# A change to a kernel

A Trainium2 kernel in Tile. Each change is traced through the code before it is run; then its result is given, and at the end why.

## The inputs

From the reference program:

~~~python
D_MODEL = 1024
BATCH = 1
SEQ = 256
DEPTH = 1
D_MIX = 512
N_BRANCH = 3
GLA_HEADS = 4
GLA_DK = 64
GLA_DV = 128
GLA_RANK = 16
GLA_TAU = 16.0
GLA_CHUNK = 64
POOL_WINDOWS = (2, 4, 8, 16)
POOL_GROUPS = 4
POOL_GC = D_MIX // POOL_GROUPS
MOBA_HEADS = 8
MOBA_DH = D_MIX // MOBA_HEADS
MOBA_BLOCK = 256
MOBA_TOPK = 3
MOBA_QBLOCK = 128
D_FF = -(-8 * D_MODEL // (3 * 256)) * 256
EPS = 1e-6
NEG = -1e30
IN_SIZES = (GLA_HEADS * GLA_DK, GLA_HEADS * GLA_DK, GLA_HEADS * GLA_DV, GLA_RANK,
            GLA_HEADS * GLA_DV, D_MIX, D_MIX, D_MIX, D_MIX, N_BRANCH * D_MODEL)
D_IN = sum(IN_SIZES)
D_FF_2 = 2816
HEAD_DIM = 64
NSA_HEADS = 8
NSA_KV_GROUPS = 2
NSA_HPG = NSA_HEADS // NSA_KV_GROUPS
CMP_BLOCK = 32
CMP_STRIDE = 16
CMP_HIDDEN = 256
SEL_BLOCK = 64
SEL_TOP_N = 16
SEL_Q_BLOCK = 64
WINDOW = 512
WIN_Q_BLOCK = 128
FOX_HEADS = 8
FOX_Q_BLOCK = 128
MEM_LEN = 256
MEM_HEADS = 4
MEM_HEAD_DIM = D_MODEL // MEM_HEADS
NUM_BUCKETS = 32
MAX_DISTANCE = 128
RMS_EPS = 1e-6
def setup_inputs(seed=0):
    out = dict(first_inputs(seed))
    for name, value in second_inputs(seed + 1).items():
        if name != "x":
            out[name + "_2"] = value
    return out
def setup_inputs(seed=0):
    import zlib
    import numpy as np
    out = dict(_drawn_inputs(seed))
    spreads = {}
    factors = {'gla_b_g': 2.933,
     'ffn1_norm_2': 8.0,
     'mix_norm_2': 8.0,
     'cmp_pos_k_2': 8.0,
     'cmp_pos_v_2': 3.42,
     'mem_q_norm_2': 8.0,
     'mem_kv_norm_2': 8.0,
     'ffn2_norm_2': 23.991,
     'final_norm_2': 8.378}
    for name, (base, spread) in spreads.items():
        noise = np.random.default_rng([zlib.crc32(name.encode()), seed]).standard_normal(out[name].shape)
        drawn = base * np.exp(spread * noise) if base else spread * noise
        out[name] = __import__('jax').numpy.asarray(drawn.astype(out[name].dtype))
    for name, factor in factors.items():
        out[name] = (out[name] * factor).astype(out[name].dtype)
    return out
~~~

## The kernel

This version passes the check below. Parts that the changes do not touch are left out, as marked.

~~~python
from contextlib import ExitStack
import numpy as np
import concourse.bacc as bacc
import concourse.bass as bass
import concourse.tile as tile
from concourse import mybir
from concourse.bass_utils import run_bass_kernel_spmd
F32 = mybir.dt.float32
F32R = mybir.dt.float32r
U32 = mybir.dt.uint32
AF = mybir.ActivationFunctionType
OP = mybir.AluOpType
AX = mybir.AxisListType
PSUM = bass.MemoryType.PSUM
T = 256
D = 1024
KD = D // 128
FF = 2816
EPS = 1e-6
NEG = -1e30
WT = 2080
WP = 520
WB = 14
HF = 6
HC = 8
GLA_SLOTS = (128, 1, 2, 4, 8, 16, 32, 64, 129)
NCMP = 15
POOL_WINDOWS = (2, 4, 8, 16)
def t5_bucket(n):
    n = np.asarray(n)
    nf = np.maximum(n, 1).astype(np.float32)
    large = 16 + (np.log(nf / np.float32(16)) / np.float32(np.log(8.0)) * np.float32(16)).astype(np.int32)
    return np.where(n < 16, np.maximum(n, 0), np.minimum(large, 31))
# ... lines 34 to 65 left out
    cols = np.concatenate([np.arange(128), np.arange(256)])[None, :]
# ... lines 67 to 92 left out
def build(nc, tc, I, out, stop=None, taps=None):
    es = ExitStack()
    with es:
        _build(nc, tc, I, out, es, stop, taps or {})
def _build(nc, tc, I, out, es, stop, taps):
    P = lambda name, bufs=1, **kw: es.enter_context(tc.tile_pool(name=name, bufs=bufs, **kw))
# ... lines 99 to 101 left out
    hp = P("h")
# ... lines 103 to 106 left out
    mm = nc.tensor.matmul
    vec, act, pool = nc.vector, nc.scalar, nc.gpsimd
    def tap(name, ap):
        if name in taps:
            nc.sync.dma_start(taps[name], ap)
    def dram2(x):
        return x[0] if len(x.shape) == 3 else x
    def bcast(x, n, off=0, parts=128):
        return bass.AP(tensor=x.tensor, offset=x.offset + off, ap=[[0, parts], [1, n]])
    ident = cp.tile([128, 128], F32, name="ident")
    half = cp.tile([128, 1], F32, name="half")
    one = cp.tile([128, 1], F32, name="one")
    vec.memset(half, -0.5)
    vec.memset(one, 1.0)
    x = xp.tile([128, 2, D], F32, name="x")
# ... lines 122 to 124 left out
    def norm_w(src, eng=nc.sync):
        t = sm.tile([128, D], F32, name="nw", tag="nw", bufs=2)
        eng.dma_start(t, bcast(src, D))
        return t
    nw0 = norm_w(I["norm_mix_pre"], nc.scalar)
    nc.scalar.dma_start(ident, I["ident"])
    def split(src, a, b, pairs=False):
        n = a * b
        raw = wp.tile([128, WT], F32, name="raw", tag="raw", bufs=3)
# ... lines 134 to 146 left out
        for a0 in range(0, a, na):
            m = na * b
            H = wp.tile([128, WP], F32R, name="wh", tag="wh", bufs=WB)
            L = wp.tile([128, WP], F32R, name="wl", tag="wl", bufs=WB)
# ... lines 151 to 163 left out
        return parts
    def wsubs(w, c0, n, K=KD, pairs=False):
        w = dram2(w)
        ks = min(K, WT // n)
        if K % ks:
            ks = K // 2
        v = w.rearrange("(k p) n -> p k n", p=128)
        return [(k0 + a0, na, H, L) for k0 in range(0, K, ks)
                for a0, na, H, L in split(v[:, k0:k0 + ks, c0:c0 + n], ks, n, pairs)]
    def mm3(ps, lh, ll, rh, rl, first, last):
        mm(ps, lh, rh, start=first, stop=False)
        mm(ps, lh, rl, start=False, stop=False)
        mm(ps, ll, rh, start=False, stop=last)
    def acc(n=512):
        return pacc.tile([128, 512], F32, name="acc", tag="acc", bufs=4)
    def tok_half(subs, n, hT, t, off=0):
        ps = acc()
        hH, hL = hT
        tot = sum(s[1] for s in subs)
        ts = slice(t * 128, t * 128 + 128)
        for k0, ks, H, L in subs:
            for k in range(ks):
                kk = k0 + k
                mm3(ps[:, :n], hH[:, kk, ts], hL[:, kk, ts], H[:, k, off:off + n], L[:, k, off:off + n],
                    kk == 0, kk == tot - 1)
        return ps
    def tok(w, c0, n, hT, evac, K=KD, subs=None):
        subs = subs or wsubs(w, c0, n, K)
        for t in range(2):
            evac(t, tok_half(subs, n, hT, t))
        return subs
    def stat(subs, sel, hT):
        ps = acc()
        hH, hL = hT
        tot = sum(s[1] for s in subs)
        for k0, ks, H, L in subs:
            for k in range(ks):
                kk = k0 + k
                mm3(ps[:, :256], sel(H[:, k]), sel(L[:, k]), hH[:, kk, :], hL[:, kk, :], kk == 0, kk == tot - 1)
        return ps[:, :256]
    def cols(j):
        return lambda w: w[:, j * 128:j * 128 + 128]
    def rsqrt(out, v):
        return pool.tensor_tensor(out, v, half.to_broadcast(list(v.shape)), op=OP.pow)
    def mean_sq(parts):
        m = sm.tile([128, 2], F32, name="ms", tag="ms", bufs=4)
        for i, p in enumerate(parts):
            sq = junk([128, 512], "sq")
            act.activation(sq, p, AF.Square, scale=1.0 / 32.0, accum_out=m[:, i:i + 1])
        return m
    def rstd_of(m, out=None):
        v = sm.tile([128, 1], F32, name="var", tag="var", bufs=4)
        vec.tensor_scalar(v, m[:, 0:1], m[:, 1:2], EPS, op0=OP.add, op1=OP.add)
        if out is None:
            out = sm.tile([128, 1], F32, name="rstd", tag="rstd", bufs=4)
        rsqrt(out, v)
        return out
    def halves(a):
        return [a[:, 0:512], a[:, 512:1024]]
    def hl_from(ps, H, L, scale=None):
        if scale is None:
            a = act.activation(H, ps, AF.Copy)
            v = vec.tensor_tensor(L, ps, H.bitcast(F32), op=OP.subtract)
        else:
            a = act.activation(H, ps, AF.Copy, scale=scale)
            v = vec.scalar_tensor_tensor(L, ps, scale, H.bitcast(F32), op0=OP.mult, op1=OP.subtract)
        return a, v
    hold = {"free": 0, "count": 0, "ins": ()}
    def hold_splits(ins, free, count):
        hold.update(free=free, count=count, ins=ins)
    def split_order(st):
        if hold["free"] > 0:
            hold["free"] -= 1
        elif hold["count"] > 0:
            hold["count"] -= 1
            for i in hold["ins"]:
                st.enter_context(tc.issue_after(i.ins))
    def tp_bank():
        return psc.tile([128, 512], F32, name="tp", tag="tp", bufs=2)
    def transposed(src, t, H, L, k0=0, scale=None):
        n = src.shape[-1] // 128
        for g in range(0, n, 4):
            tp = tp_bank()
            for k in range(4):
                last = nc.tensor.transpose(tp[:, k * 128:k * 128 + 128], src[:, (g + k) * 128:(g + k + 1) * 128],
                                           ident)
            ts = slice(t * 128, t * 128 + 128)
            hl = hl_from(tp.rearrange("p (k t) -> p k t", k=4), H[:, k0 + g:k0 + g + 4, ts],
                         L[:, k0 + g:k0 + g + 4, ts], scale)
        return last, hl
    def hT_tiles(k=KD):
        return (hp.tile([128, k, T], F32R, name="hH", tag="h8", bufs=4),
                hp.tile([128, k, T], F32R, name="hL", tag="h8", bufs=4))
    def small_T(ap, n):
        return (ap.tile([128, 4, T], F32R, name="oH", tag="oT", bufs=n),
                ap.tile([128, 4, T], F32R, name="oL", tag="oT", bufs=n))
    def junk(shape, name):
        return sm.tile(shape, F32, name=name, tag="junk", bufs=3)
    def wide(name):
        return hp.tile([128, 2, D], F32, name=name, tag="h8", bufs=4)
    def norm_half(src, nw, t, hT):
        r = rstd_of(mean_sq(halves(src)))
        y = junk([128, D], "y")
        for c, (yc, sc, wc) in enumerate(zip(halves(y), halves(src), halves(nw))):
            vec.scalar_tensor_tensor(yc, sc, r, wc, op0=OP.mult, op1=OP.mult)
            transposed(yc, t, hT[0], hT[1], k0=c * 4)
    def norm_hT(src, nw):
        hT = hT_tiles()
        for t in range(2):
            norm_half(src[:, t], nw, t, hT)
        return hT
    def scaled_hT(src, nw, free, count):
        hT = hT_tiles()
        rs = sm.tile([128, 2], F32, name="rs", tag="rs", bufs=2)
# ... lines 278 to 287 left out
    def post_norm(t, ps, nw):
        r = rstd_of(mean_sq(ps))
        y = junk([128, D], "py")
        for p, yc, xc, wc in zip(ps, halves(y), halves(x[:, t]), halves(nw)):
            vec.scalar_tensor_tensor(yc, p, r, wc, op0=OP.mult, op1=OP.mult)
            vec.tensor_tensor(xc, xc, yc, op=OP.add)
    def ffn(src, nw, wg, wu, wd, post, fill=None):
        hT, rs = scaled_hT(src, nw, HF, HC)
        KF = FF // 128
        with tc.tile_pool(name="ffn", bufs=1) as fp:
# ... lines 298 to 301 left out
            def flush():
                while late:
                    late.pop(0)()
            for c0 in range(0, FF, 512):
                n = min(512, FF - c0)
                nk = n // 128
                H = fp.tile([128, nk, T], F32R, name="pH%d" % c0)
                L = fp.tile([128, nk, T], F32R, name="pL%d" % c0)
# ... lines 310 to 312 left out
                for t in range(2):
                    ps = tok_half(sg, n, hT, t)
                    flush()
                    g = fp.tile([128, 512], F32, name="g", tag="g", bufs=4)
# ... lines 317 to 324 left out
                    def tail(g=gs[t], t=t, n=n, nk=nk, H=H, L=L):
                        tp = tp_bank()
                        for k in range(nk):
                            nc.tensor.transpose(tp[:, k * 128:k * 128 + 128], g[:, k * 128:k * 128 + 128], ident)
                        ts = slice(t * 128, t * 128 + 128)
                        hl_from(tp[:, :n].rearrange("p (k t) -> p k t", k=nk), H[:, :, ts], L[:, :, ts])
# ... lines 331 to 350 left out
    def out_proj(w, hT, post):
        ps = [[None, None], [None, None]]
        subs = [wsubs(w, c * 512, 512) for c in range(2)]
        for c in range(2):
            for t in range(2):
                ps[t][c] = tok_half(subs[c], 512, hT, t)
        for t in range(2):
            post(t, ps[t])
    def add_half(scale):
        def post(t, ps):
            for c in range(2):
                cs = slice(c * 512, c * 512 + 512)
                vec.scalar_tensor_tensor(x[:, t, cs], ps[c], scale, x[:, t, cs], op0=OP.mult, op1=OP.add)
        return post
    def heads_attn(ap, q, k, v, bias, n=8):
        o = [acc(), acc()]
        sums = ap.tile([128, 2, 8], F32, name="sums", tag="sums", bufs=2)
        for h in range(n):
            sc = psc.tile([128, 512], F32, name="sc", tag="sc", bufs=2)
# ... lines 370 to 372 left out
            s = ap.tile([128, 384], F32, name="s", tag="as", bufs=2)
            bias(h, s, sc)
            nm = ap.tile([128, 2], F32, name="nm", tag="nm", bufs=3)
# ... lines 376 to 382 left out
            pT = ap.tile([128, 384], F32, name="pT", tag="apT", bufs=2)
# ... lines 384 to 392 left out
    def log_sigmoid(ap, z, n, tag):
        m = junk([128, 2, n], "lsm")
        vec.scalar_tensor_tensor(m, z, -1.0, z, op0=OP.mult, op1=OP.min)
        act.activation(m, m, AF.Exp)
        act.activation(m, m, AF.Ln, bias=one)
        vec.scalar_tensor_tensor(m, z, 0.0, m, op0=OP.min, op1=OP.subtract)
        return m
    def gated(ap, m, th, y, first, eng):
        if first:
            vec.scalar_tensor_tensor(m, th, 1.0, y, op0=OP.add, op1=OP.mult)
        else:
            tmp = junk([128, 512], "gtmp")
            vec.scalar_tensor_tensor(tmp, th, 1.0, y, op0=OP.add, op1=OP.mult)
            return eng.tensor_tensor(m, m, tmp, op=OP.add)
    def block1_mixer():
        hT = norm_hT(x, nw0)
        w_in = I["w_in"]
        with tc.tile_pool(name="b1", bufs=1) as ap, ExitStack() as gs:
            gp = gs.enter_context(tc.tile_pool(name="b1g", bufs=1))
            lev_f = wp.tile([128, WT], F32, name="levf", tag="raw", bufs=3)[:, :9 * 128]
            nc.sync.dma_start(lev_f, I["levels"])
            lev = gp.tile([128, 9 * 128], F32R, name="lev")
            lmask = gp.tile([128, 7, 64], F32, name="lmask")
            nc.sync.dma_start(lmask, I["level_mask"].rearrange("p (l n) -> p l n", l=7))
            wg2 = gp.tile([33, 256], F32, name="wg2")
# ... lines 418 to 420 left out
            g1 = gp.tile([33, T], F32, name="g1")
            vec.memset(g1, 0.0)
            vec.memset(g1[32:33], 1.0)
            gnw = gp.tile([128, 128], F32, name="gnw")
# ... lines 425 to 431 left out
            for t in range(2):
                ps = psc.tile([128, 512], F32, name="lg", tag="tp", bufs=2)
# ... lines 434 to 436 left out
            gH = gp.tile([128, 2, 256], F32R, name="gH")
            gL = gp.tile([128, 2, 256], F32R, name="gL")
            hl_from(g, gH, gL)
            gq = gp.tile([128, 2, T], F32, name="gq")
            gk = gp.tile([128, 2, T], F32, name="gk")
# ... lines 442 to 448 left out
            gv = gp.tile([128, 2, 512], F32, name="gv")
            def ev(t, ps):
                act.activation(gv[:, t], ps, AF.Copy)
            tok(w_in, 512, 512, hT, ev)
            AT = gp.tile([128, 4, 3, 128], F32, name="AT")
            for j in range(2):
                f = wide("f").rearrange("p a (s t) -> p a s t", s=8)
                for t in range(2):
                    for c in range(2):
                        ps = psc.tile([128, 512], F32, name="dl", tag="tp", bufs=2)
# ... lines 459 to 469 left out
                for e in range(2):
                    h = 2 * j + e
                    rs = slice(e * 64, e * 64 + 64)
                    dg = psc.tile([128, 512], F32, name="dg", tag="sc", bufs=2)
# ... lines 474 to 480 left out
                    for t in range(2):
                        lp = psc.tile([128, 512], F32, name="lp", tag="sc", bufs=2)
# ... lines 483 to 492 left out
            sr = gp.tile([128, 2, 512], F32, name="sr")
            def ev(t, ps):
                th = junk([128, 512], "th")
                act.activation(th, ps, AF.Tanh, scale=0.5)
                vec.scalar_tensor_tensor(sr[:, t], th, 1.0, ps, op0=OP.add, op1=OP.mult)
                srv = sr[:, t].rearrange("p (h d) -> p h d", h=4)
                pool.tensor_tensor(srv, srv, gnw[:, None, :].to_broadcast([128, 4, 128]), op=OP.mult)
            tok(w_in, 1040, 512, hT, ev)
            oa = small_T(ap, 2)
            for t in range(2):
# ... lines 503 to 512 left out
                ss = gp.tile([128, 4], F32, name="gss", tag="gss", bufs=2)
                vec.tensor_reduce(ss, sq, axis=AX.X, op=OP.add)
                vec.tensor_scalar(ss, ss, 1.0 / 128.0, EPS, op0=OP.mult, op1=OP.add)
                r = gp.tile([128, 4], F32, name="grs", tag="grs", bufs=2)
                rsqrt(r, ss)
                ya = junk([128, 512], "ya")
                for h in range(4):
                    hs = slice(h * 128, h * 128 + 128)
                    vec.scalar_tensor_tensor(ya[:, hs], o[:, hs], r[:, h:h + 1], sr[:, t, hs], op0=OP.mult,
                                             op1=OP.mult)
                transposed(ya, t, oa[0], oa[1])
                tap("gla%d" % t, ya)
            ths = {}
            def gates(bs, c):
                for b in bs:
                    th = ap.tile([128, 2, 512], F32, name="gth%d%d" % (b, c), tag="gth", bufs=4)
                    ths[b, c] = th
                    def ev(t, ps):
                        act.activation(th[:, t], ps, AF.Tanh, scale=0.5)
                    tok(w_in, 3600 + b * D + c * 512, 512, hT, ev)
            gates([1, 0, 2], 0)
            gs.close()
            bp = gs.enter_context(tc.tile_pool(name="b1m", bufs=1))
            dist = bp.tile([128, 384], F32, name="dist")
            nc.sync.dma_start(dist, I["dist"])
            braw = wp.tile([128, WT], F32, name="band", tag="raw", bufs=3)
# ... lines 539 to 542 left out
            psl = bp.tile([128, 4], F32, name="psl")
            with nc.allow_non_contiguous_dma("small vector"):
                nc.sync.dma_start(psl, I["pool_scale"][0].rearrange("(g p) -> p g", p=128))
            u = junk([128, 2, 512], "u")
            def ev(t, ps):
                act.activation(u[:, t], ps, AF.Copy)
            tok(w_in, 1552, 512, hT, ev)
            ob = small_T(bp, 4)
            for g in range(4):
                cs = slice(g * 128, g * 128 + 128)
                ps = psc.tile([128, 512], F32, name="pl", tag="tp", bufs=2)
                mm(ps[:, 0:256], u[:, 0, cs], band[:, g, 0:256], start=True, stop=False)
# ... lines 555 to 557 left out
                ps2 = psc.tile([128, 512], F32, name="pl2", tag="tp", bufs=2)
                mm(ps2[:, 0:256], pw[:, g], pg, start=True, stop=True)
                hl_from(ps2[:, 0:256], ob[0][:, g], ob[1][:, g], psl[:, g:g + 1])
            mq = bp.tile([128, 4, T], F32, name="mq")
            mk = bp.tile([128, 4, T], F32, name="mk")
            sub = wsubs(w_in, 2064, 512)
            for j in range(4):
                ps = stat(sub, cols(j), hT)
                act.activation(mq[:, j], ps, AF.Copy, scale=0.125)
            sub = wsubs(w_in, 2576, 512)
            for j in range(4):
                ps = stat(sub, cols(j), hT)
                vec.tensor_copy(mk[:, j], ps)
            mv = bp.tile([128, 2, 512], F32, name="mv")
            def ev(t, ps):
                act.activation(mv[:, t], ps, AF.Copy)
            tok(w_in, 3088, 512, hT, ev)
            def bias(h, s, sc):
                vec.scalar_tensor_tensor(s, dist, -(2.0 ** -(h + 1)), sc[:, :384], op0=OP.mult, op1=OP.add)
            rs = lambda h: slice((h % 2) * 64, (h % 2) * 64 + 64)
            o, sums = heads_attn(bp, lambda h: mq[rs(h), h // 2], lambda h: mk[rs(h), h // 2],
                                 lambda s, h: mv[:, s, h * 64:h * 64 + 64], bias)
            rc = bp.tile([128, 2, 8], F32, name="rc")
            vec.reciprocal(rc, sums)
            oc = small_T(bp, 4)
            for t in range(2):
                ym = junk([128, 512], "ym")
# ... lines 585 to 590 left out
            def branch(b, c):
                wn, oT = (("w_branch_a", oa), ("w_branch_b", ob), ("w_branch_c", oc))[b]
                th = ths[b, c]
                def ev(t, ps):
                    last_add.append(gated(bp, mixed[:, t, c * 512:c * 512 + 512], th[:, t], ps, b == 1,
                                          vec if b == 2 else pool))
                tok(I[wn], c * 512, 512, oT, ev, K=4)
            gates([1], 1)
            branch(1, 0)
# ... lines 600 to 607 left out
            for t in range(2):
                last = transposed(mixed[:, t], t, mT[0], mT[1], scale=0.5)[0]
                tap("mixed%d" % t, mixed[:, t])
            with tc.issue_after(last.ins), tc.issue_after(last_add[-1].ins):
# ... lines 612 to 614 left out
    def block2_mixer():
        hT = norm_hT(x, norm_w(I["mix_norm_2"]))
        w = I["mix_w_in_2"]
        with tc.tile_pool(name="b2", bufs=1) as ap, ExitStack() as gs:
            with tc.tile_pool(name="b2v", bufs=1) as vp:
                mem_v(vp)
            bp = gs.enter_context(tc.tile_pool(name="b2n", bufs=1))
            sub = wsubs(w, 512, 384)
            sel = bp.tile([128, 32], F32, name="sel")
            nc.sync.dma_start(sel, I["cmp_sum"])
            X = hp.tile([128, 16, 128], F32R, name="X", tag="h8", bufs=4)
            act.activation(X.rearrange("p i (a n) -> p i a n", n=32)[:, :, :, 30:32],
                           sel[:, 0:1, None, None].to_broadcast([128, 16, 4, 2]), AF.Copy, scale=0.0)
            for j, nm in enumerate(("k", "v")):
                kv2 = bp.tile([128, 2, 128], F32, name="kv2" + nm)
                tmp = bp.tile([128, 2, 128], F32, name="kvt", tag="kvt", bufs=1)
                ps = stat(sub, cols(j), hT)
                pv = ps.rearrange("p (t r) -> p r t", r=2)
                vec.tensor_copy(kv2[0:64, 0], pv[0:64, 0])
                act.activation(tmp[0:64, 1], pv[0:64, 1], AF.Copy)
                act.activation(tmp[64:128, 0], pv[64:128, 0], AF.Copy)
                vec.tensor_copy(kv2[64:128, 1], pv[64:128, 1])
                nc.sync.dma_start(kv2[64:128, 0], tmp[0:64, 1])
                nc.sync.dma_start(kv2[0:64, 1], tmp[64:128, 0])
                pos = bp.tile([128, 16], F32, name="pos" + nm)
                with nc.allow_non_contiguous_dma("small table"):
                    nc.sync.dma_start(pos, I["cmp_pos_%s_2" % nm][0].rearrange("(i r) d -> (r d) i", r=2))
                xk = bp.tile([128, 16, 2, NCMP], F32, name="xk", tag="xk", bufs=1)
                for g in range(2):
                    src = bass.AP(tensor=kv2.tensor, offset=kv2[:, g].offset,
                                  ap=[list(kv2.ap[0]), [1, 16], [8, NCMP]])
                    vec.tensor_tensor(xk[:, :, g], src, pos[:, :, None].to_broadcast([128, 16, NCMP]), op=OP.add)
                e0 = 64 if nm == "v" else 0
                xkf = xk.rearrange("p i g c -> p i (g c)")
                act.activation(X[:, :, e0:e0 + 30], xkf, AF.Copy)
                vec.tensor_tensor(X[:, :, e0 + 32:e0 + 62], xkf, X[:, :, e0:e0 + 30].bitcast(F32), op=OP.subtract)
            ks_ = bp.tile([128, T], F32, name="ks_")
            vec.tensor_copy(ks_, stat(sub, cols(2), hT))
            qn = bp.tile([128, 4, T], F32, name="qn")
            sub = wsubs(w, 0, 512, pairs=True)
            for j in range(4):
                ps = stat(sub, cols(j), hT)
                act.activation(qn[:, j], ps, AF.Copy, scale=0.125)
            sub = wsubs(w, 896, 408)
            kw_ = bp.tile([128, T], F32, name="kw_")
            vec.tensor_copy(kw_, stat(sub, cols(1), hT))
            vsw = bp.tile([128, 2, 384], F32, name="vsw")
            gth = bp.tile([128, 2, 24], F32, name="gth")
            def ev(t, ps):
                act.activation(vsw[:, t], ps[:, 0:384], AF.Copy)
                act.activation(gth[:, t], ps[:, 384:408], AF.Tanh, scale=0.5)
            tok(w, 896, 408, hT, ev, subs=sub)
            tb = bp.tile([33, 8], F32, name="tb")
            vec.memset(tb, 1.0)
# ... lines 669 to 673 left out
            dr = dp.tile([8, 128, 384], F32, name="dr")
            db = dp.tile([8, 512], F32, name="db")
            for oh, n in ((oht, 384), (ohc, 512)):
                ps = tp_bank()
                mm(ps[0:8, :n], tb, oh, start=True, stop=True)
                rr = junk([8, 512], "rr")
                vec.tensor_copy(rr[:, :n], ps[0:8, :n])
                if n == 384:
                    nc.sync.dma_start(dr, rr[:, None, :n].to_broadcast([8, 128, n]))
                else:
                    nc.sync.dma_start(db, rr)
            Tz = wide("Tz").rearrange("p a (b n) -> p (a b) n", n=256)
# ... lines 686 to 688 left out
            for h in range(8):
                nc.sync.dma_start(bT[h * 15:h * 15 + 15],
                                    bass.AP(tensor=db.tensor, offset=db.offset + h * 512 + 1,
                                            ap=[[16, NCMP], [1, 256]]))
            flip = bp.tile([120, 120], F32, name="flip")
            nc.sync.dma_start(flip, I["cmp_flip"])
            bcm = bp.tile([128, 2, 120], F32, name="bcm")
            for t in range(2):
                ps = tp_bank()
                mm(ps[:, 0:120], bT[:, t * 128:t * 128 + 128], flip, start=True, stop=True)
                vec.tensor_copy(bcm[:, t], ps[:, 0:120])
            cmask = bp.tile([128, 2, NCMP], F32, name="cmask")
            nc.sync.dma_start(cmask, I["cmp_mask"].rearrange("p (t c) -> p t c", t=2))
            chead = bp.tile([120, 8], F32, name="chead")
            nc.sync.dma_start(chead, I["cmp_head"])
            crep = bp.tile([NCMP, 120], F32, name="crep")
            nc.sync.dma_start(crep, I["cmp_rep"])
            ths = {}
            def gate2(b, c):
                th = ap.tile([128, 2, 512], F32, name="g2th%d%d" % (b, c), tag="gth", bufs=4)
                ths[b, c] = th
                def ev(t, ps):
                    act.activation(th[:, t], ps, AF.Tanh, scale=0.5)
                tok(w, 2848 + b * D + c * 512, 512, hT, ev)
            gate2(0, 0)
            kc = bp.tile([128, NCMP], F32, name="kc")
            vc = bp.tile([NCMP, 128], F32, name="vc")
            w1 = [dram2(I["cmp_%s_w1_2" % nm]).rearrange("(i p) n -> p i n", p=128) for nm in ("k", "v")]
            hps = acc()
            for i0 in range(0, 16, 4):
                for k0, ks, H, L in split([w[:, i0:i0 + 4] for w in w1], 4, 512):
                    for k in range(ks):
                        i = i0 + k0 + k
                        mm(hps, X[:, i], H[:, k], start=i == 0, stop=False)
                        mm(hps, X[:, i], L[:, k], start=False, stop=i == 15)
            hsb = junk([128, 512], "hsb")
            act.activation(hsb, hps, AF.Copy)
            gate2(0, 1)
            for n, nm in enumerate(("k", "v")):
                hid = bp.tile([128, 2, 2, NCMP], F32, name="hid", tag="hid", bufs=2)
                w2 = bp.tile([128, 2, 64], F32, name="w2", tag="w2", bufs=1)
                nc.sync.dma_start(w2, dram2(I["cmp_%s_w2_2" % nm]).rearrange("(k p) n -> p k n", p=128))
                ps = tp_bank()
                rs = slice(n * 64, n * 64 + 64)
                for m in range(2):
                    c0 = n * 256 + m * 128
                    mm(ps[:, m * 32:m * 32 + 32], hsb[rs, c0:c0 + 128], sel[rs], start=True, stop=True)
                hx = bp.tile([128, 2, 30], F32, name="hx", tag="hx", bufs=2)
                vec.tensor_copy(hx, ps[:, 0:64].rearrange("p (m n) -> p m n", m=2)[:, :, 0:30])
                h3 = bp.tile([128, 2, 30], F32, name="h3", tag="hx3", bufs=2)
                vec.tensor_tensor(h3, hx, hx, op=OP.mult)
                vec.tensor_scalar(h3, h3, 0.044715, 1.0, op0=OP.mult, op1=OP.add)
                vec.tensor_tensor(h3, h3, hx, op=OP.mult)
                act.activation(h3, h3, AF.Tanh, scale=float(np.sqrt(2.0 / np.pi)))
                vec.tensor_scalar(hx, hx, 0.5, None, op0=OP.mult)
                vec.scalar_tensor_tensor(hid.rearrange("p m g c -> p m (g c)"), h3, 1.0, hx, op0=OP.add, op1=OP.mult)
                ps = tp_bank()
                for g in range(2):
                    for m in range(2):
                        if nm == "k":
                            mm(ps[g * 64:g * 64 + 64, 0:NCMP], w2[:, m], hid[:, m, g], start=m == 0, stop=m == 1)
                        else:
                            mm(ps[0:NCMP, g * 64:g * 64 + 64], hid[:, m, g], w2[:, m], start=m == 0, stop=m == 1)
                if nm == "k":
                    vec.tensor_copy(kc, ps[:, 0:NCMP])
                else:
                    vec.tensor_copy(vc, ps[0:NCMP, 0:128])
            ps = tp_bank()
            mm(ps[0:120, 0:128], crep, vc, start=True, stop=True)
            vrep = junk([120, 128], "vrep")
            vec.tensor_copy(vrep, ps[0:120, 0:128])
            vbd = bp.tile([120, 2, 4, 64], F32, name="vbd")
            for g in range(2):
                vec.tensor_tensor(vbd[:, g], vrep[:, None, g * 64:g * 64 + 64].to_broadcast([120, 4, 64]),
                                  chead[:, g * 4:g * 4 + 4, None].to_broadcast([120, 4, 64]), op=OP.mult)
            grow = lambda h: slice((h // 4) * 64, (h // 4) * 64 + 64)
            on = bp.tile([128, 2, 512], F32, name="on")
            h8 = lambda a: a.rearrange("p (h d) -> p h d", h=8)
            def combine(i, t, o, sums, first):
                rc = bp.tile([128, 8], F32, name="rcn", tag="rcn", bufs=2)
                vec.reciprocal(rc, sums)
                fac = bp.tile([128, 8], F32, name="fac", tag="fac", bufs=2)
                vec.scalar_tensor_tensor(fac, gth[:, t, i * 8:i * 8 + 8], 1.0, rc, op0=OP.add, op1=OP.mult)
                vec.tensor_scalar(fac, fac, 0.5, None, op0=OP.mult)
                fb = fac[:, :, None].to_broadcast([128, 8, 64])
                if first:
                    vec.tensor_tensor(h8(on[:, t]), h8(o), fb, op=OP.mult)
                else:
                    tmp = junk([128, 512], "ctmp")
                    vec.tensor_tensor(h8(tmp), h8(o), fb, op=OP.mult)
                    pool.tensor_tensor(on[:, t], on[:, t], tmp, op=OP.add)
            for t in range(2):
                ts = slice(t * 128, t * 128 + 128)
                sc = [psc.tile([128, 512], F32, name="csc", tag="sc", bufs=2) for g in range(2)]
                pc = bp.tile([128, 8, NCMP], F32, name="pc", tag="pc", bufs=2)
                for h in range(8):
                    g = h // 4
                    mm(sc[g][:, (h % 4) * 16:(h % 4) * 16 + NCMP], qn[grow(h), h % 4, ts], kc[grow(h)],
                       start=True, stop=True)
                for g in range(2):
                    vec.tensor_tensor(pc[:, g * 4:g * 4 + 4],
                                      sc[g][:, 0:64].rearrange("p (h c) -> p h c", h=4)[:, :, 0:NCMP],
                                      bcm[:, t, g * 60:g * 60 + 60].rearrange("p (h c) -> p h c", h=4), op=OP.add)
                mx = bp.tile([128, 8], F32, name="mx", tag="cmx", bufs=2)
                vec.tensor_reduce(mx, pc, axis=AX.X, op=OP.max)
                vec.tensor_tensor(pc, pc, mx[:, :, None].to_broadcast([128, 8, NCMP]), op=OP.subtract)
                act.activation(pc, pc, AF.Exp)
                sums = bp.tile([128, 8], F32, name="cs", tag="cmx", bufs=2)
                vec.tensor_reduce(sums, pc, axis=AX.X, op=OP.add)
                vec.tensor_tensor(pc, pc, cmask[:, t, None, :].to_broadcast([128, 8, NCMP]), op=OP.mult)
                tp = tp_bank()
                nc.tensor.transpose(tp[0:120, 0:128], pc.rearrange("p h c -> p (h c)"), ident)
                pcT = bp.tile([120, 128], F32, name="pcT", tag="pcT", bufs=2)
# ... lines 802 to 806 left out
            def bias(h, s, sc):
                vec.tensor_tensor(s[:, 0:128], sc[:, 0:128], Tz[:, h, 128:256], op=OP.add)
                vec.tensor_tensor(s[:, 128:384], sc[:, 128:384], Tz[:, h], op=OP.add)
            for i, (kk, v0) in enumerate(((ks_, 0), (kw_, 256))):
                o, sums = heads_attn(bp, lambda h: qn[grow(h), h % 4], lambda h: kk[grow(h)],
                                     lambda s, h: vsw[:, s, v0 + (h // 4) * 64:v0 + (h // 4) * 64 + 64], bias)
                for t in range(2):
                    combine(1 + i, t, o[t], sums[:, t], False)
            oa = small_T(ap, 4)
            for t in range(2):
                transposed(on[:, t], t, oa[0], oa[1])
                tap("nsa%d" % t, on[:, t])
            for b, c in ((1, 0), (1, 1)):
                gate2(b, c)
            gs.close()
            bp = gs.enter_context(tc.tile_pool(name="b2f", bufs=1))
            tri = bp.tile([128, 256], F32, name="tri")
            nc.sync.dma_start(tri, I["tri"])
            causal = bp.tile([128, 128], F32, name="causal")
            nc.sync.dma_start(causal, I["causal"])
            bfg = bp.tile([128, 8], F32, name="bfg")
            nc.sync.dma_start(bfg, bcast(I["mix_b_forget_2"], 8))
            qf = bp.tile([128, 4, T], F32, name="qf")
            kf = bp.tile([128, 4, T], F32, name="kf2")
            vf = bp.tile([128, 2, 512], F32, name="vf")
            fz = bp.tile([128, 2, 8], F32, name="fz")
            sub = wsubs(w, 2328 + 260, 260)
            def ev(t, ps):
                act.activation(vf[:, t, 260:512], ps[:, 0:252], AF.Copy)
                vec.tensor_tensor(fz[:, t], ps[:, 252:260], bfg, op=OP.add)
            tok(w, 0, 260, hT, ev, subs=sub)
            lf = log_sigmoid(bp, fz, 8, "f")
            cps = tp_bank()
            mm(cps[:, 0:8], tri[:, 0:128], lf[:, 0], start=True, stop=True)
            mm(cps[:, 8:16], tri[:, 128:256], lf[:, 0], start=True, stop=False)
            mm(cps[:, 8:16], tri[:, 0:128], lf[:, 1], start=False, stop=True)
            ct = bp.tile([128, 2, 8], F32, name="ct")
            vec.tensor_copy(ct, cps[:, 0:16].rearrange("p (t h) -> p t h", t=2))
            cps = tp_bank()
            mm(cps[0:8, 0:256], lf[:, 0], tri, start=True, stop=False)
            mm(cps[0:8, 128:256], lf[:, 1], tri[:, 0:128], start=False, stop=True)
            cr = bp.tile([8, 256], F32, name="cr")
            act.activation(cr, cps[0:8, 0:256], AF.Copy, scale=-1.0)
            dc = dp.tile([8, 256], F32, name="dc")
            nc.sync.dma_start(dc, cr)
            fb = bp.tile([128, 8, 384], F32, name="fb")
            nc.sync.dma_start(fb[:, :, 128:384], bass.AP(tensor=dc.tensor, offset=dc.offset,
                                                           ap=[[0, 128], [256, 8], [1, 256]]))
            cb = causal[:, None, :].to_broadcast([128, 8, 128])
            pool.tensor_tensor(fb[:, :, 0:128], fb[:, :, 128:256], cb, op=OP.add)
            pool.tensor_tensor(fb[:, :, 256:384], fb[:, :, 256:384], cb, op=OP.add)
            def ev(t, ps):
                act.activation(vf[:, t, 0:260], ps[:, 0:260], AF.Copy)
            tok(w, 2328, 260, hT, ev)
            sub = wsubs(w, 1304, 512)
            for j in range(4):
                act.activation(qf[:, j], stat(sub, cols(j), hT), AF.Copy, scale=0.125)
            sub = wsubs(w, 1816, 512)
            for j in range(4):
                vec.tensor_copy(kf[:, j], stat(sub, cols(j), hT))
            def bias(h, s, sc):
                vec.scalar_tensor_tensor(s[:, 0:128], sc[:, 0:128], ct[:, 0, h:h + 1], fb[:, h, 0:128], op0=OP.add,
                                         op1=OP.add)
                vec.scalar_tensor_tensor(s[:, 128:384], sc[:, 128:384], ct[:, 1, h:h + 1], fb[:, h, 128:384],
                                         op0=OP.add, op1=OP.add)
            rs = lambda h: slice((h % 2) * 64, (h % 2) * 64 + 64)
            o, sums = heads_attn(bp, lambda h: qf[rs(h), h // 2], lambda h: kf[rs(h), h // 2],
                                 lambda s, h: vf[:, s, h * 64:h * 64 + 64], bias)
            rc = bp.tile([128, 2, 8], F32, name="rc2")
            vec.reciprocal(rc, sums)
            ob = small_T(ap, 4)
            for t in range(2):
                ym = junk([128, 512], "ym")
                vec.tensor_tensor(h8(ym), h8(o[t]), rc[:, t, :, None].to_broadcast([128, 8, 64]), op=OP.mult)
                transposed(ym, t, ob[0], ob[1])
                tap("fox%d" % t, ym)
            mixed = wide("mixed")
            for b, (wn, oT) in enumerate((("w_up_nsa_2", oa), ("w_up_fox_2", ob))):
                for c in range(2):
                    def ev(t, ps):
                        gated(bp, mixed[:, t, c * 512:c * 512 + 512], ths[b, c][:, t], ps, b == 0, vec)
                    tok(I[wn], c * 512, 512, oT, ev, K=4)
            mT = hT_tiles()
            for t in range(2):
                transposed(mixed[:, t], t, mT[0], mT[1], scale=0.5)
            out_proj(I["mix_w_out_2"], mT, add_half(1.0))
    mkv = dp.tile([128, 2, 8, T], F32, name="mkv")
    mnT = []
    def mem_norm():
        nw = norm_w(I["mem_kv_norm_2"])
        mnT.extend(hT_tiles())
        for t in range(2):
            mt = wp.tile([128, WT], F32, name="memx", tag="raw", bufs=3)[:, :D]
            nc.sync.dma_start(mt, I["mem_2"][0, t * 128:t * 128 + 128])
            norm_half(mt, nw, t, mnT)
    def mem_k(c):
        def fill(fp):
            for u in range(2):
                sub = wsubs(I["mem_w_kv_2"], c * 512 + u * 256, 256)
                for j in range(2):
                    sp = fp.tile([128, T], F32, name="sp", tag="sp", bufs=2)
                    act.activation(sp, stat(sub, cols(j), mnT), AF.Copy)
                    nc.sync.dma_start(mkv[:, 0, c * 4 + u * 2 + j], sp)
        return fill
    def mem_v(fp):
        for u in range(4):
            def ev(t, ps):
                sp = fp.tile([128, T], F32, name="sp", tag="sp", bufs=2)
                act.activation(sp, ps[:, :T], AF.Copy)
                nc.sync.dma_start(mkv[:, 1, t * 4 + u], sp)
            tok(I["mem_w_kv_2"], D + u * 256, 256, mnT, ev)
    def mem_attn():
        with tc.tile_pool(name="mem", bufs=1) as ap:
            kv = ap.tile([128, 2, 8, T], F32, name="mkvs")
            nc.sync.dma_start(kv, mkv)
            kT = kv[:, 0]
            v = kv[:, 1].rearrange("p (t k) d -> p t (k d)", t=2)
            hT, rs = scaled_hT(x, norm_w(I["mem_q_norm_2"]), HF, HC)
            qT = ap.tile([128, 8, T], F32, name="mqT")
            for c in range(2):
                sub = wsubs(I["mem_w_q_2"], c * 512, 512)
                for j in range(4):
                    act.activation(qT[:, c * 4 + j], stat(sub, cols(j), hT), AF.Copy, scale=1.0 / 16.0)
            oT = hT_tiles()
            scs = []
            for h in range(4):
                sc = acc()
                scs.append(sc)
                for t in range(2):
                    ts = slice(t * 128, t * 128 + 128)
                    for k in range(2):
                        mm(sc[:, t * 256:t * 256 + 256], qT[:, 2 * h + k, ts], kT[:, 2 * h + k], start=k == 0,
                           stop=k == 1)
            for h in range(4):
                sums = ap.tile([128, 2], F32, name="msum", tag="msum", bufs=2)
                nm = ap.tile([128, 2], F32, name="mnm", tag="mnm", bufs=2)
                p = ap.tile([128, 2, 256], F32, name="mp", tag="mp", bufs=2)
                scv = scs[h].rearrange("p (t m) -> p t m", t=2)
                vec.tensor_reduce(nm, scv, axis=AX.X, op=OP.max, negate=True)
                vec.tensor_tensor(nm, nm, rs, op=OP.mult)
                for t in range(2):
                    act.activation(p[:, t], scv[:, t], AF.Exp, bias=nm[:, t:t + 1], scale=rs[:, t:t + 1],
                                   accum_out=sums[:, t:t + 1])
                rc = ap.tile([128, 2], F32, name="mrc", tag="mrc", bufs=2)
                vec.reciprocal(rc, sums)
                tp = tp_bank()
                tpv = tp.rearrange("p (m t) -> p m t", m=2)
                for t in range(2):
# ... lines 955 to 957 left out
                pT = ap.tile([128, 2, 256], F32, name="mpT", tag="mpT", bufs=2)
                act.activation(pT, tpv, AF.Copy)
                o = psc.tile([128, 512], F32, name="mo", tag="sc", bufs=2)
                for d in range(2):
                    cs = slice(h * 256 + d * 128, h * 256 + d * 128 + 128)
                    for m in range(2):
                        mm(o[:, d * 256:d * 256 + 256], v[:, m, cs], pT[:, m], start=m == 0, stop=m == 1)
                hl_from(o.rearrange("p (d t) -> p d t", d=2), oT[0][:, 2 * h:2 * h + 2], oT[1][:, 2 * h:2 * h + 2])
            out_proj(I["mem_w_o_2"], oT, add_half(1.0))
    def final():
        nw = norm_w(I["final_norm_2"])
        for t in range(2):
            r = rstd_of(mean_sq(halves(x[:, t])))
            y = junk([128, D], "y")
            for c, (yc, xc, wc) in enumerate(zip(halves(y), halves(x[:, t]), halves(nw))):
                vec.scalar_tensor_tensor(yc, xc, r, wc, op0=OP.mult, op1=OP.mult)
                (nc.sync if c else nc.scalar).dma_start(out[0, t * 128:t * 128 + 128, c * 512:c * 512 + 512], yc)
    def dump():
        nc.sync.dma_start(out[0].rearrange("(h p) d -> p h d", p=128), x)
# ... lines 977 to 995 left out
_INS = [
    "x", "norm_mix_pre", "w_in", "gla_w_g2", "gla_b_g", "gla_norm", "pool_w", "pool_scale", "w_branch_a",
    "w_branch_b", "w_branch_c", "w_out", "norm_mix_post", "norm_ffn_pre", "ffn_w_gate", "ffn_w_up", "ffn_w_down",
    "norm_ffn_post", "mem_2", "rel_bias_table_2", "ffn1_norm_2", "ffn1_w_gate_2", "ffn1_w_up_2", "ffn1_w_down_2",
    "mix_norm_2", "mix_w_in_2", "mix_b_forget_2", "cmp_pos_k_2", "cmp_pos_v_2", "cmp_k_w1_2", "cmp_k_w2_2",
    "cmp_v_w1_2", "cmp_v_w2_2", "w_up_nsa_2", "w_up_fox_2", "mix_w_out_2", "mem_q_norm_2", "mem_kv_norm_2",
    "mem_w_q_2", "mem_w_kv_2", "mem_w_o_2", "ffn2_norm_2", "ffn2_w_gate_2", "ffn2_w_up_2", "ffn2_w_down_2",
    "final_norm_2",
]
def kernel(**inputs):
    nc = bacc.Bacc("TRN2", target_bir_lowering=False, num_devices=1)
    arrays = {n: np.ascontiguousarray(inputs[n]) for n in _INS}
    arrays.update(shape_constants())
    I = {n: nc.dram_tensor("in_" + n, a.shape, mybir.dt.from_np(a.dtype), kind="ExternalInput").ap()
         for n, a in arrays.items()}
    out = nc.dram_tensor("out", (1, T, D), F32, kind="ExternalOutput").ap()
    with tile.TileContext(nc, schedule_with_timeline_sim=True) as tc:
        build(nc, tc, I, out)
    r = run_bass_kernel_spmd(nc, [{"in_" + n: a for n, a in arrays.items()}], core_ids=[0])
    return r.results[0]["out"]
~~~

## The check

Each version is built for the chip and then run in the instruction-level simulator with its race detector on. The run must end, and the outputs must be finite and agree with the reference within bounds. A version can fail by a data race, a semaphore race, a deadlock, NaN or inf, wrong values, a read of memory that it has not written, or a refusal by the build. The simulator fills memory that was never written with NaN and refuses most reads of bytes that still belong to an earlier tile. Tile gives a tile its slot at its first write; tiles of one tag take their slots in the order in which the code first writes them, while other ready work may be reordered; a deadlock over slots is found when the kernel is built.

## Change 1, to the kernel above

~~~diff
--- before.py
+++ after.py
@@ -704,13 +704,19 @@
             crep = bp.tile([NCMP, 120], F32, name="crep")
             nc.sync.dma_start(crep, I["cmp_rep"])
             ths = {}
-            def gate2(b, c):
-                th = ap.tile([128, 2, 512], F32, name="g2th%d%d" % (b, c), tag="gth", bufs=4)
+            def gate2(gp, b, c):
+                th = gp.tile([128, 2, 512], F32, name="g2th%d%d" % (b, c), tag="gth", bufs=2)
                 ths[b, c] = th
                 def ev(t, ps):
                     act.activation(th[:, t], ps, AF.Tanh, scale=0.5)
                 tok(w, 2848 + b * D + c * 512, 512, hT, ev)
-            gate2(0, 0)
+            gate2(ap, 0, 0)
+            qf = ap.tile([128, 4, T], F32, name="qf")
+            kf = ap.tile([128, 4, T], F32, name="kf2")
+            vf = ap.tile([128, 2, 512], F32, name="vf")
+            fz = ap.tile([128, 2, 8], F32, name="fz")
+            bfg = ap.tile([128, 8], F32, name="bfg")
+            nc.sync.dma_start(bfg, bcast(I["mix_b_forget_2"], 8))
             kc = bp.tile([128, NCMP], F32, name="kc")
             vc = bp.tile([NCMP, 128], F32, name="vc")
             w1 = [dram2(I["cmp_%s_w1_2" % nm]).rearrange("(i p) n -> p i n", p=128) for nm in ("k", "v")]
@@ -723,36 +729,43 @@
                         mm(hps, X[:, i], L[:, k], start=False, stop=i == 15)
             hsb = junk([128, 512], "hsb")
             act.activation(hsb, hps, AF.Copy)
-            gate2(0, 1)
+            def ev(t, ps):
+                act.activation(vf[:, t, 260:512], ps[:, 0:252], AF.Copy)
+                vec.tensor_tensor(fz[:, t], ps[:, 252:260], bfg, op=OP.add)
+            tok(w, 2328 + 260, 260, hT, ev)
+            w2 = bp.tile([128, 2, 2, 64], F32, name="w2")
+            hx = bp.tile([128, 4, 32], F32, name="hx")
+            h3 = bp.tile([128, 4, 32], F32, name="h3")
             for n, nm in enumerate(("k", "v")):
-                hid = bp.tile([128, 2, 2, NCMP], F32, name="hid", tag="hid", bufs=2)
-                w2 = bp.tile([128, 2, 64], F32, name="w2", tag="w2", bufs=1)
-                nc.sync.dma_start(w2, dram2(I["cmp_%s_w2_2" % nm]).rearrange("(k p) n -> p k n", p=128))
+                nc.sync.dma_start(w2[:, n], dram2(I["cmp_%s_w2_2" % nm]).rearrange("(k p) n -> p k n", p=128))
+                rs = slice(n * 64, n * 64 + 64)
                 ps = tp_bank()
-                rs = slice(n * 64, n * 64 + 64)
                 for m in range(2):
                     c0 = n * 256 + m * 128
                     mm(ps[:, m * 32:m * 32 + 32], hsb[rs, c0:c0 + 128], sel[rs], start=True, stop=True)
-                hx = bp.tile([128, 2, 30], F32, name="hx", tag="hx", bufs=2)
-                vec.tensor_copy(hx, ps[:, 0:64].rearrange("p (m n) -> p m n", m=2)[:, :, 0:30])
-                h3 = bp.tile([128, 2, 30], F32, name="h3", tag="hx3", bufs=2)
-                vec.tensor_tensor(h3, hx, hx, op=OP.mult)
-                vec.tensor_scalar(h3, h3, 0.044715, 1.0, op0=OP.mult, op1=OP.add)
-                vec.tensor_tensor(h3, h3, hx, op=OP.mult)
-                act.activation(h3, h3, AF.Tanh, scale=float(np.sqrt(2.0 / np.pi)))
-                vec.tensor_scalar(hx, hx, 0.5, None, op0=OP.mult)
-                vec.scalar_tensor_tensor(hid.rearrange("p m g c -> p m (g c)"), h3, 1.0, hx, op0=OP.add, op1=OP.mult)
-                ps = tp_bank()
-                for g in range(2):
-                    for m in range(2):
-                        if nm == "k":
-                            mm(ps[g * 64:g * 64 + 64, 0:NCMP], w2[:, m], hid[:, m, g], start=m == 0, stop=m == 1)
-                        else:
-                            mm(ps[0:NCMP, g * 64:g * 64 + 64], hid[:, m, g], w2[:, m], start=m == 0, stop=m == 1)
-                if nm == "k":
-                    vec.tensor_copy(kc, ps[:, 0:NCMP])
-                else:
-                    vec.tensor_copy(vc, ps[0:NCMP, 0:128])
+                vec.tensor_copy(hx[:, 2 * n:2 * n + 2], ps[:, 0:64].rearrange("p (m n) -> p m n", m=2))
+            vec.tensor_tensor(h3, hx, hx, op=OP.mult)
+            vec.tensor_scalar(h3, h3, 0.044715, 1.0, op0=OP.mult, op1=OP.add)
+            vec.tensor_tensor(h3, h3, hx, op=OP.mult)
+            act.activation(h3, h3, AF.Tanh, scale=float(np.sqrt(2.0 / np.pi)))
+            vec.tensor_scalar(hx, hx, 0.5, None, op0=OP.mult)
+            vec.scalar_tensor_tensor(h3, h3, 1.0, hx, op0=OP.add, op1=OP.mult)
+            gate2(ap, 0, 1)
+            ps = tp_bank()
+            for g in range(2):
+                for m in range(2):
+                    mm(ps[g * 64:g * 64 + 64, 0:NCMP], w2[:, 0, m], h3[:, m, g * NCMP:g * NCMP + NCMP],
+                       start=m == 0, stop=m == 1)
+            vec.tensor_copy(kc, ps[:, 0:NCMP])
+            ps = tp_bank()
+            for g in range(2):
+                for m in range(2):
+                    mm(ps[0:NCMP, g * 64:g * 64 + 64], h3[:, 2 + m, g * NCMP:g * NCMP + NCMP], w2[:, 1, m],
+                       start=m == 0, stop=m == 1)
+            vec.tensor_copy(vc, ps[0:NCMP, 0:128])
+            def ev(t, ps):
+                act.activation(vf[:, t, 0:260], ps[:, 0:260], AF.Copy)
+            tok(w, 2328, 260, hT, ev)
             ps = tp_bank()
             mm(ps[0:120, 0:128], crep, vc, start=True, stop=True)
             vrep = junk([120, 128], "vrep")
@@ -812,29 +825,19 @@
                                      lambda s, h: vsw[:, s, v0 + (h // 4) * 64:v0 + (h // 4) * 64 + 64], bias)
                 for t in range(2):
                     combine(1 + i, t, o[t], sums[:, t], False)
-            oa = small_T(ap, 4)
+            sub = wsubs(w, 1304, 512)
+            for j in range(4):
+                act.activation(qf[:, j], stat(sub, cols(j), hT), AF.Copy, scale=0.125)
+            oa = small_T(ap, 2)
             for t in range(2):
                 transposed(on[:, t], t, oa[0], oa[1])
                 tap("nsa%d" % t, on[:, t])
-            for b, c in ((1, 0), (1, 1)):
-                gate2(b, c)
             gs.close()
             bp = gs.enter_context(tc.tile_pool(name="b2f", bufs=1))
             tri = bp.tile([128, 256], F32, name="tri")
             nc.sync.dma_start(tri, I["tri"])
             causal = bp.tile([128, 128], F32, name="causal")
             nc.sync.dma_start(causal, I["causal"])
-            bfg = bp.tile([128, 8], F32, name="bfg")
-            nc.sync.dma_start(bfg, bcast(I["mix_b_forget_2"], 8))
-            qf = bp.tile([128, 4, T], F32, name="qf")
-            kf = bp.tile([128, 4, T], F32, name="kf2")
-            vf = bp.tile([128, 2, 512], F32, name="vf")
-            fz = bp.tile([128, 2, 8], F32, name="fz")
-            sub = wsubs(w, 2328 + 260, 260)
-            def ev(t, ps):
-                act.activation(vf[:, t, 260:512], ps[:, 0:252], AF.Copy)
-                vec.tensor_tensor(fz[:, t], ps[:, 252:260], bfg, op=OP.add)
-            tok(w, 0, 260, hT, ev, subs=sub)
             lf = log_sigmoid(bp, fz, 8, "f")
             cps = tp_bank()
             mm(cps[:, 0:8], tri[:, 0:128], lf[:, 0], start=True, stop=True)
@@ -855,12 +858,6 @@
             cb = causal[:, None, :].to_broadcast([128, 8, 128])
             pool.tensor_tensor(fb[:, :, 0:128], fb[:, :, 128:256], cb, op=OP.add)
             pool.tensor_tensor(fb[:, :, 256:384], fb[:, :, 256:384], cb, op=OP.add)
-            def ev(t, ps):
-                act.activation(vf[:, t, 0:260], ps[:, 0:260], AF.Copy)
-            tok(w, 2328, 260, hT, ev)
-            sub = wsubs(w, 1304, 512)
-            for j in range(4):
-                act.activation(qf[:, j], stat(sub, cols(j), hT), AF.Copy, scale=0.125)
             sub = wsubs(w, 1816, 512)
             for j in range(4):
                 vec.tensor_copy(kf[:, j], stat(sub, cols(j), hT))
@@ -874,7 +871,10 @@
                                  lambda s, h: vf[:, s, h * 64:h * 64 + 64], bias)
             rc = bp.tile([128, 2, 8], F32, name="rc2")
             vec.reciprocal(rc, sums)
-            ob = small_T(ap, 4)
+            for c in range(2):
+                gate2(bp, 1, c)
+            ob = hp.tile([128, 2, 4, T], F32R, name="ob", tag="h8", bufs=4)
+            ob = (ob[:, 0], ob[:, 1])
             for t in range(2):
                 ym = junk([128, 512], "ym")
                 vec.tensor_tensor(h8(ym), h8(o[t]), rc[:, t, :, None].to_broadcast([128, 8, 64]), op=OP.mult)
~~~

### Trace

1. The hunks, in order.
- Hunk 1: `gate2` takes its pool as an argument, tag `gth` goes from 4 to 2 slots; `qf`, `kf`, `vf`, `fz`, `bfg` move from pool `b2f` to `ap`.
- Hunk 2: the `tok` at column 2588 (writes `vf[:, t, 260:512]`, `fz`) moves up; `w2` becomes [128,2,2,64], `hx` and `h3` become [128,4,32], `hid` goes; the gelu runs once; `gate2(ap, 0, 1)` and the `tok` at column 2328 move. Tags `tp`, `acc`, `junk`.
- Hunk 3: the `qf` projection moves before `gs.close()`; tag `oT` goes from 4 to 2 slots; the gates of branch 1 leave.
- Hunk 4: the old `vf` and `qf` blocks are removed.
- Hunk 5: `gate2(bp, 1, c)` runs after the last attention; `ob` becomes one tile [128,2,4,256] of tag `h8` (4 slots).

2. Tags `gth` and `oT`. Do the smaller counts starve a tile? In `ap`, `gth` receives `g2th00` and `g2th01` only: 2 tiles, 2 slots. In `b2f` it receives `g2th10` and `g2th11`: again 2 and 2. `small_T(ap, 2)` is called once, for `oa`, giving `oH` and `oL`; `ob` has left the tag. No tile waits for a slot in either tag.

3. Tag `h8`, the tightest count. `hT` holds 2 slots. Its last readers are now the matmuls of `gate2(bp, 1, 1)`. `X` is last read by the `hps` matmuls, `Tz` by the earlier `bias`, both before `gs.close()`. The first writes then come in the order `ob`, `mixed`, `mT[0]`, `mT[1]`. At the write of `ob`: `hT` 2 + `ob` = 3. At `mixed`: at most 4. `mT[0]` and `mT[1]` need the two `hT` slots. Does the release of `hT` depend on anything later? The gates need weights, an `acc` bank and their `th` tile, none of which depends on `ob`, `mixed` or `mT`. After the release the set is `ob`, `mixed`, `mT[0]`, `mT[1]` = 4, and `ob` also frees after its `tok(..., K=4)`. Size: 2·4·256·4 = 8192 bytes, equal to `hH` at 8·256·4 = 8192, so the tag does not grow. There is no cycle on `h8`.

4. Tag `acc` (4 banks) around the late gates. `o = [acc(), acc()]` stays live until `vec.tensor_tensor(h8(ym), h8(o[t]), ...)`, which the code places after the gates. Two banks remain. Gate (1,0): t=0 takes the third, t=1 the fourth. Gate (1,1): t=0 needs one back, released by `act.activation(th[:, t], ps, AF.Tanh, ...)` of gate (1,0), whose `th` has its own slot (step 2). Nothing in that chain waits on `ym`. The rest of `heads_attn` is left out; its printed lines take `acc` only for `o`. The moved `qf` stats follow `combine(2, t, o[t], ...)`, and each frees its bank by its own copy. In hunk 2, `hps` holds 1 bank and the `tok` takes 2: 3 of 4.

5. Space, per partition. `ap` before: `gth` 4·4096 + `oT` 4·4096 = 32768. After: 8192 + 8192 + `qf` 4096 + `kf` 4096 + `vf` 4096 + `fz` 64 + `bfg` 32 = 28768. `b2n` before: `hid` 2·240, `w2` 512, `hx` 2·240, `hx3` 2·240 = 1952 before padding. After: 1024 + 512 + 512 = 2048, a growth under 100 bytes against 4000 saved in `ap`. `b2f` gains 8192 and loses 12384. Both phases shrink.

6. The widened read of PSUM. `vec.tensor_copy(hx[:, 2 * n:2 * n + 2], ps[:, 0:64]...)` now includes columns 30, 31, 62, 63. Are they written? `mm(ps[:, m * 32:m * 32 + 32], hsb[rs, c0:c0 + 128], sel[rs], start=True, stop=True)` writes columns 0:32 for m=0 and 32:64 for m=1, on all 128 partitions. The second `start` clears bits; the Trainium skill, "PSUM — Partial Sum Buffer", states that data stays readable. `sel` [128,32] is loaded whole, and `hsb` is copied whole from `hps`, whose operand `X` has columns 30:32 of each 32 zeroed and the others written. The values of `cmp_sum` are in lines left out. n=0 fills `hx[:, 0:2]`, n=1 fills `hx[:, 2:4]`, so all 128 columns are written before `h3 = hx * hx`.

7. Row tiles. n=0 uses rows 0:64 and n=1 rows 64:128, now close together on TensorE. The same page warns that different row tiles must not write one bank at once. `ps = tp_bank()` stands inside the `n` loop, so each has its own tile; a slot is reused only after the `tensor_copy` that reads it.

8. Indices into `h3`. The old `hid[:, m, g]` was column g·15 to g·15+15 of row m. The new slice `g * NCMP:g * NCMP + NCMP` gives 0:15 and 15:30. Keys use `h3[:, m]` with `w2[:, 0, m]` (c0 = 0, 128); values use `h3[:, 2 + m]` with `w2[:, 1, m]` (c0 = 256, 384). Columns 30:32 are never read by a matmul. The last gelu line reads and writes `h3` element for element, after `hx` is halved, giving (tanh+1)·0.5·x. For `kc`, g=0 writes partitions 0:64 and g=1 64:128; for `vc`, group g=0 (columns 0:64) ends at m=1 before g=1 starts, so no open sum loses its bits. All VectorE operands start at partition 0, with at most one PSUM input.

9. Tag `junk` (3 slots). `hsb` is live across the `tok` at 2588, whose `ev` takes no `junk`. `vrep` comes after the last read of `hsb`. `split` is partly left out. The printed lines keep one `junk` tile live here.

10. Moved reads and names. `tok(w, 2328 + 260, 260, hT, ev)` builds `wsubs(w, 2588, 260, 8)`, the call the old `subs=sub` carried; ks = min(8, 2080 // 260) = 8. `bfg` is loaded before its add. `fz` is written for t=0,1 before `log_sigmoid`; `vf` columns 0:260 and 260:512 cover 512; `qf[:, 0..3]` is written before the last `heads_attn`; `kf` keeps its writer. All live in `ap`, which outlasts `gs.close()`. The `w` of `for w in w1` is local to the comprehension, so `w` is still `mix_w_in_2`. `ths[1, c]` is set before `gated` reads it. The removed blocks carried no explicit waits or `issue_after`; their ordering comes from tile accesses.

11. `ob` as one tile. `transposed` writes `ob[:, 0][:, 0:4, ts]` on ScalarE and `ob[:, 1][:, 0:4, ts]` on VectorE, disjoint halves, with the read of `H.bitcast(F32)` tracked after its write. t=0 covers tokens 0:128, t=1 128:256. `tok_half` reads `hH[:, kk, ts]`, kk = 0..3, dtype F32R as the weights. Every byte read is written.

12. Weighing. No certain fault was found. The riskiest new access is the first write of `mT` with `ob` in `h8`; it is closed by `gate2(bp, 1, c)` standing before `ob = hp.tile(...)` and depending on nothing later. Next is the 64-column PSUM copy, closed by the 32-wide matmuls. A slot cycle through unprinted lines is the residual risk. The version is expected to pass.

Verdict before the run: it passes the check (chance of passing: 85 in 100).

### Result

The version passed the check.

## Why change 1 passed

A near version failed with a data race:

~~~text
PsumBankConflict: PSUM bank conflict (core 0): PE WRITE(tp_7332) and the earlier PE WRITE(tp_7332) both use PSUM bank 5, partitions 0-31, and nothing orders them: the earlier instruction is PE instruction #3844 and engine PE is only synchronized with PE instructions through #3794. PSUM collision: two Tensor Engine matmuls from different row tiles (stationary operands at SBUF partitions 0 and 64, tiling mode 64x128) write the same PSUM bank quadrant (partitions 0-127 and 0-127) without ordering. The PE array runs different row tiles of one tiling mode concurrently; on trn2 this is NRT error 1004 (PSUM_COLLISION) at 4 or more fp32 columns per matmul and silently wrong sums at 1-2 columns.
[cut]
~~~

From that version to this one:

~~~diff
--- before.py
+++ after.py
@@ -734,17 +734,15 @@
                 vec.tensor_tensor(fz[:, t], ps[:, 252:260], bfg, op=OP.add)
             tok(w, 2328 + 260, 260, hT, ev)
-            ps = tp_bank()
             w2 = bp.tile([128, 2, 2, 64], F32, name="w2")
+            hx = bp.tile([128, 4, 32], F32, name="hx")
+            h3 = bp.tile([128, 4, 32], F32, name="h3")
             for n, nm in enumerate(("k", "v")):
                 nc.sync.dma_start(w2[:, n], dram2(I["cmp_%s_w2_2" % nm]).rearrange("(k p) n -> p k n", p=128))
                 rs = slice(n * 64, n * 64 + 64)
+                ps = tp_bank()
                 for m in range(2):
                     c0 = n * 256 + m * 128
-                    mm(ps[:, (n * 2 + m) * 32:(n * 2 + m) * 32 + 32], hsb[rs, c0:c0 + 128], sel[rs],
-                       start=True, stop=True)
-            hx = bp.tile([128, 4, 32], F32, name="hx")
-            h3 = bp.tile([128, 4, 32], F32, name="h3")
-            hv = ps[:, 0:128].rearrange("p (m n) -> p m n", m=4)
-            vec.tensor_copy(hx, hv)
+                    mm(ps[:, m * 32:m * 32 + 32], hsb[rs, c0:c0 + 128], sel[rs], start=True, stop=True)
+                vec.tensor_copy(hx[:, 2 * n:2 * n + 2], ps[:, 0:64].rearrange("p (m n) -> p m n", m=2))
             vec.tensor_tensor(h3, hx, hx, op=OP.mult)
             vec.tensor_scalar(h3, h3, 0.044715, 1.0, op0=OP.mult, op1=OP.add)
~~~

The easiest place to break was the pair of summing matmuls for keys and values, which the change brings close together on TensorE. With `rs = slice(n * 64, n * 64 + 64)`, the operands `hsb[rs, c0:c0 + 128]` and `sel[rs]` start at partition 0 for n=0 and at 64 for n=1: two row tiles, both writing partitions 0-127.

The deciding rule stands in the message and in the Trainium skill, "PSUM — Partial Sum Buffer", which agree: different row tiles of one tiling mode must not write one bank × quadrant unordered, even at disjoint columns. The chip reports error 1004 from 4 fp32 columns up; these matmuls write 32.

The near version called `ps = tp_bank()` once before the loop, so four matmuls wrote columns 0:32, 32:64, 64:96, 96:128 of one tile. The message names `tp_7332` for both writes, bank 5, stationary operands at partitions 0 and 64, PE instruction #3844 as the earlier one; the pair is likely a matmul of n=0 and one of n=1.

Here `ps = tp_bank()` stands inside the loop, as in the original kernel. Each row tile writes its own tile; the two are either live in different banks, or the slot is reused only after `vec.tensor_copy(hx[:, 2 * n:2 * n + 2], ...)` has read it. The chip itself: not run.

The trace in hindsight. Step 7 decided it: it named the row-tile rule and the line `ps = tp_bank()` inside the `n` loop, which is where the near version differs. The sums recount: `ap` 32768 to 28768, `b2n` 1952 to 2048, `b2f` losing 12384 and gaining 8192, `ob` 8192 bytes.

Steps 4, 6, 9 and 10 rested partly on left-out lines (`heads_attn`, the values of `cmp_sum`, `split`). The pass settles, for the build and the simulator, the doubt of step 12 about a slot cycle through unprinted lines, the `h8` count of step 3, and the 64-column copy of step 6.

To carry over. When a change merges or hoists a PSUM allocation over several matmuls, compare the start partitions of their operands: matmuls from different row tiles (here 0 and 64) of one tiling mode that write the same partitions, with nothing that orders them, each need their own PSUM tile, even at disjoint columns.
